# A change to a kernel

A Trainium2 kernel in raw Bass. Each change is traced through the code before it is run; then its result is given, and at the end why.

## The inputs

From the reference program:

~~~python
D_MODEL = 1024
BATCH = 1
SEQ = 2048
DEPTH = 1
DEC_BATCH = 8
DEC_SEQ = 16
PAST_LEN = 512
CHUNK = 64
HEAD_DIM = 64
N_FOX_HEADS = 8
FOX_WIDTH = N_FOX_HEADS * HEAD_DIM
SSM_CH_PER_GROUP = 16
SSM_GROUPS = 16
SSM_WIDTH = SSM_GROUPS * SSM_CH_PER_GROUP
SSM_STATE = 64
N_MEM_HEADS = 4
MEM_WIDTH = N_MEM_HEADS * HEAD_DIM
N_MEM = 256
MIX_WIDTH = FOX_WIDTH + SSM_WIDTH + MEM_WIDTH
Q_BLOCK = 128
EPS = 1e-6
IN_SIZES = (FOX_WIDTH, FOX_WIDTH, FOX_WIDTH, FOX_WIDTH, N_FOX_HEADS, SSM_WIDTH, SSM_WIDTH, MEM_WIDTH, MEM_WIDTH)
IN_COLS = 4 * FOX_WIDTH + N_FOX_HEADS + 2 * SSM_WIDTH + 2 * MEM_WIDTH
kernel_name = "hybrid_fox_s5_memory_stream_step"
~~~

The reference program's inputs, by name, type and shape:

~~~text
x_prompt: float32 [1, 2048, 1024]
x_sample: float32 [8, 16, 1024]
mem_prompt: float32 [1, 256, 1024]
cache_fox_k: float32 [1, 8, 512, 8, 64]
cache_fox_v: float32 [1, 8, 512, 8, 64]
cache_fox_logf: float32 [1, 8, 512, 8]
state_ssm_re: float32 [1, 8, 16, 64]
state_ssm_im: float32 [1, 8, 16, 64]
cache_mem_k: float32 [1, 8, 256, 4, 64]
cache_mem_v: float32 [1, 8, 256, 4, 64]
norm_g: float32 [1, 1024]
w_in: float32 [1, 1024, 3080]
b_forget: float32 [1, 8]
fox_q_norm: float32 [1, 64]
fox_k_norm: float32 [1, 64]
ssm_a_re: float32 [1, 16, 64]
ssm_a_im: float32 [1, 16, 64]
ssm_log_dt: float32 [1, 16]
ssm_b_re: float32 [1, 16, 64, 16]
ssm_b_im: float32 [1, 16, 64, 16]
ssm_c_re: float32 [1, 16, 16, 64]
ssm_c_im: float32 [1, 16, 16, 64]
ssm_d: float32 [1, 16, 16]
w_glu: float32 [1, 256, 256]
b_glu: float32 [1, 256]
mem_norm: float32 [1, 1024]
w_mem_kv: float32 [1, 1024, 512]
mem_q_norm: float32 [1, 64]
mem_k_norm: float32 [1, 64]
w_out: float32 [1, 1024, 1024]
~~~

## The kernel

This version passes the check below. Parts that the changes do not touch are left out, as marked.

~~~python
from contextlib import ExitStack
import numpy as np
import concourse.bass as bass
from concourse import mybir
P = 128
D_MODEL = 1024
KC = D_MODEL // P
SEQ = 2048
DEC_BATCH = 8
DEC_SEQ = 16
TOKENS = SEQ + DEC_BATCH * DEC_SEQ
TILES = TOKENS // P
PROMPT_TILES = SEQ // P
PAST = 512
HD = 64
FOX_HEADS = 8
FOX = FOX_HEADS * HD
GROUPS = 16
CH = 16
SSM = GROUPS * CH
STATE = 64
MEM_HEADS = 4
MEM = MEM_HEADS * HD
N_MEM = 256
EPS = 1e-6
MASKED = -1e30
C_FQ, C_FK, C_FV, C_FG = 0, FOX, 2 * FOX, 3 * FOX
C_FF = 4 * FOX
C_SU = C_FF + FOX_HEADS
C_SG = C_SU + SSM
C_MQ = C_SG + SSM
C_MG = C_MQ + MEM
C_END = C_MG + MEM
# ... lines 34 to 36 left out
ALU = mybir.AluOpType
ACT = mybir.ActivationFunctionType
AX = mybir.AxisListType
class Names:
    pass
class Place:
    def __init__(self, nc, stack, prefix, keeper=None):
        self.nc, self.stack, self.prefix, self.sems = nc, stack, prefix, [] if keeper is None else keeper.sems
        if keeper is None:
            stack.callback(self.clear)
    def clear(self):
        if self.sems:
            self.nc.clear_and_free_semaphores(self.sems)
            self.nc.all_engine_barrier()
    def sb(self, name, shape, dt=F32):
        return self.stack.enter_context(self.nc.sbuf_tensor(f"{self.prefix}_{name}", shape, dt))
    def ps(self, name, shape, dt=F32):
        return self.stack.enter_context(self.nc.psum_tensor(f"{self.prefix}_{name}", shape, dt))
    def sem(self, name):
        self.sems.append(self.nc.alloc_semaphore(name=f"{self.prefix}_{name}"))
        return self.sems[-1]
def fl(ap):
    return ap.bitcast(F32)
PASSES = ("state", "keys", "values", "queries", "memkv", "memq", "gate")
COLUMNS = {"state": ((C_FF, FOX_HEADS + 2 * SSM),), "keys": ((C_FK, FOX),), "values": ((C_FV, FOX),),
           "queries": ((C_FQ, FOX),), "memq": ((C_MQ, 2 * MEM),), "gate": ((C_FG, FOX),), "memkv": ((0, 2 * MEM),)}
HEADS = {"keys": FOX_HEADS, "queries": FOX_HEADS, "memq": MEM_HEADS, "memkv": MEM_HEADS}
ROOM = 26624
CONSTS = 8
GATED = {"state": SSM, "memq": MEM, "gate": FOX}
WIDE = 512 + FOX_HEADS
MEM_TILE = TILES
PARTS = ((0, 3), (3, 6), (6, 8))
SPLIT = ("keys", "queries", "memkv", "memq")
LOADED = 7
class Room:
    def __init__(self, ap):
        self.ap, self.at = ap, 0
    def take(self, *dims, rows=P, at=None):
        n = int(np.prod(dims))
        if at is None:
            at, self.at = self.at, self.at + n
        flat = self.ap[0:rows, at:at + n]
        names = "abcde"[:len(dims)]
        if len(dims) == 1:
            return flat
        return flat.rearrange(f"p ({' '.join(names)}) -> p {' '.join(names)}", **dict(zip(names, dims)))
def projection_visits():
    items = []
    for p in PASSES:
        tiles = [PROMPT_TILES] + list(range(PROMPT_TILES)) if p != "memkv" else [MEM_TILE, MEM_TILE + 1]
        for n, t in enumerate(tiles):
            items.append((p, t, True))
            if p == "state" and n in (7, 12):
                items.append((p, MEM_TILE + (n == 12), False))
    visits = [(p, t, j) for j, (p, t, product) in enumerate(items) if product]
    return items, visits
# ... lines 94 to 98 left out
    def slot(v):
        if behind and v >= behind[0][0]:
            order.extend(behind.pop(0)[1])
# ... lines 102 to 136 left out
    def __init__(self):
        self.steps = {}
    def put(self, slot, *step):
        self.steps.setdefault(slot, []).append(step)
        return slot
    def listed(self, shift=0):
        return [self.steps.get(n, []) for n in range(max(self.steps) + 1)]
LEVELS = (SEQ // 16).bit_length() - 1
PREP_TAIL = 1 + 4 + 6 + 2 + 12 + 12
SCAN = [(True, k) for k in range(LEVELS)] + [(False, k) for k in range(LEVELS - 2, -1, -1)]
# ... lines 147 to 243 left out
def sample_steps(s, start):
    PERIOD = 9
# ... lines 246 to 273 left out
ROW_M = 3 * P // 4
def before_attention(nc, K, D, I, O):
    items, visits = projection_visits()
    NV = len(visits)
# ... lines 278 to 293 left out
    def upto(v, passes, each=1):
        return sum(each if isinstance(each, int) else each[p] for p, _, _ in visits[:max(v + 1, 0)] if p in passes)
    def heads_upto(v):
        return upto(v, HEADS)
    def gates_upto(v):
        return upto(v, GATED)
    def turns_upto(v):
        return upto(v, ("state",) + tuple(HEADS))
    def plains_upto(v):
        return upto(v, ("values", "memkv"))
    def turn_bank(v):
        p = visits[v][0]
        if p in ("keys", "queries"):
            return v % 2
        return 0 if p == "state" or p in HEADS else None
    def turned_before(v):
        return max((turns_upto(w) for w in range(v) if turn_bank(w) == turn_bank(v)), default=0)
    g_banks = [([0, 1], [2, 3])[v % 2] if p == "state" else [v % 3] for v, (p, _, _) in enumerate(visits)]
    def visit_before(v):
        return max((w for w in range(v) if set(g_banks[w]) & set(g_banks[v])), default=None)
    def same_pass_parity(v, passes):
        return upto(v - 1, passes)
# ... lines 316 to 320 left out
    NX = sum(1 for p, _, _ in items if p == "state")
    def split_upto(j):
        return sum(1 for p, _, product in items[:max(j + 1, 0)] if p == "state" and product)
    def turned_loads(j):
        return sum(1 for i in range(NX, j + 1) if i % 2 == j % 2)
    def low_loads(v):
        return sum(1 for w in range(TILES, v + 1) if w % 3 == v % 3 and visits[w][0] not in SPLIT)
    def low_made(j):
        return sum(1 for p, _, _ in items[NX:max(j + 1, NX)] if p in SPLIT)
# ... lines 330 to 348 left out
    def stored_upto(v, b):
        return sum(len(natural_of[w]) for w in range(v + 1) if w % 2 == b)
    def turned_stored_upto(v, b):
        return sum(1 for w in range(v + 1) if w % 2 == b and visits[w][0] in HEADS)
    L = 16
    PAIRS = GROUPS // 2
    NB = SEQ // L
    NBS = NB + DEC_BATCH
    J = TOKENS // 8
    NS = PAIRS * DEC_BATCH
# ... lines 359 to 361 left out
    ROUND = 12582912.0
    RE, IM = 0, 1
    CHUNK = GROUPS // 4 * J
    C = FOX_HEADS
    NG = TILES * C
    NSC = DEC_BATCH * C
    T = DEC_SEQ
    KT = PAST // P
    HP, MP = FOX_HEADS // 2, MEM_HEADS // 2
    MROWS = MEM_HEADS * T
    KEYS = PAST + T
    TILE = 2 * T
    with ExitStack() as stack:
# ... lines 375 to 390 left out
        stage = a.sb("stage", [P, 2, FOX])
# ... lines 392 to 411 left out
        s_wh, s_wl, s_wpart = a.sem("w_hi"), a.sem("w_lo"), a.sem("w_part")
# ... lines 413 to 430 left out
        scan, before = r.take(2, PAIRS, NBS, at=scan_at), r.take(2, PAIRS, NBS, at=scan_at + 2 * PAIRS * NBS)
# ... lines 432 to 455 left out
        NA, NB_LOADS, NC_LOADS, NLOAD = 2 + 2, 2 + 1, 4, 1 + 2
# ... lines 457 to 487 left out
        def keys_read(b):
            return 3 * (b + 1), 2 * (b + 1)
        def ys(k):
            return u[:, 4 * k:4 * k + 4, :].rearrange("p g j -> p (g j)")
        def s5_done(eng):
            eng.wait_ge(s_stored, 16 * S5_STORES)
        def sync_program(sp):
            for what, *n in order:
                if what == "weights_in":
# ... lines 497 to 500 left out
                    if n[0]:
                        sp.wait_ge(s_wl, KC * (n[0] - 1) + c + 1)
                    for c0, m in COLUMNS[p]:
                        sp.dma_start(raw[:, c, at:at + m], w[c * P:(c + 1) * P, c0:c0 + m]).then_inc(s_w[c], 16)
# ... lines 505 to 588 left out
                if what == "second":
                    v = n[0]
                    for kind, at, m, dst in natural_of[v]:
# ... lines 592 to 595 left out
                        if kind == "plain":
                            sp.wait_ge(s_pstage, plains_upto(v))
                        sp.dma_start(dst, stage[:, v % 2, at:at + m]).then_inc(s_out[v % 2], 16)
                if what == "turn" and visits[n[0]][0] in HEADS:
                    v = n[0]
# ... lines 601 to 675 left out
                def keys_in(b, f):
                    if f < KT:
                        sp.dma_start(kc[:, f, :], D.cache_k[b, f * P:(f + 1) * P, :]).then_inc(s_kload[f], 16)
                    else:
                        sp.dma_start(mk[:, :, :], D.cache_mk[b, :, :].rearrange("(k p) c -> p k c", p=P)).then_inc(s_kload[f], 16)
                def values_in(b):
                    sp.dma_start(vc[:, :, :], D.cache_v[b, :, :].rearrange("(k p) c -> p k c", p=P)).then_inc(s_vload, 16)
                    sp.dma_start(mv[:, :, :], D.cache_mv[b, :, :].rearrange("(k p) c -> p k c", p=P)).then_inc(s_vload, 16)
                    sp.dma_start(vn[0:T, :], D.o_v_s[b * T:(b + 1) * T, :]).then_inc(s_vload, 16)
                def decay_in(b):
                    sp.dma_start(dec[0:FOX_HEADS, :], D.decay_s[b, :, :]).then_inc(s_dload, 16)
# ... lines 687 to 717 left out
        def tensor_program(pe):
            X = nc.tensor
            for what, *n in order:
# ... lines 721 to 733 left out
                if what == "product":
# ... lines 735 to 758 left out
                    for c, h in steps:
# ... lines 760 to 768 left out
                        if fresh and h == 0:
                            pe.wait_ge(s_wl, KC * pass_of[p] + c + 1)
                        x = (xh[:, v % 2, c, :], xl[:, v % 3, c, :])[h]
                        for ws in ((wh, wl), (wh,))[h]:
# ... lines 773 to 999 left out
        def scalar_program(act):
            F = nc.scalar.activation
            act.dma_start(gains[:, 0, :], I["norm_g"][0].rearrange("(c p) -> p c", p=P), allow_slow_non_contiguous=True)\
                .then_inc(s_norm, 16)
            for what, *n in order:
                if what == "weights":
# ... lines 1006 to 1012 left out
                    for c in range(1 if (k, part) == (0, 0) else PARTS[part][0], PARTS[part][1]):
# ... lines 1014 to 1018 left out
                        F(wh[:, c, 0:m], raw[:, c, 0:m], ACT.Copy,
                          scale=gains[:, int(p == "memkv"), c:c + 1]).then_inc(s_wh, 1)
                if what == "square" or what == "x" and n[0]:
                    j = n[0]
# ... lines 1023 to 1026 left out
                if what == "x":
# ... lines 1028 to 1033 left out
                    for h in range(2):
                        act.wait_ge(s_xt, 2 * j + h + 1)
                        if items[j][2]:
                            F(xh[:, item_visit[j] % 2, 4 * h:4 * h + 4, :], xt_ps[h][:, :, :], ACT.Copy).then_inc(s_xth, 1)
                        F(xu[:, j % 2, 4 * h:4 * h + 4, :], xt_ps[h][:, :, :], ACT.Copy).then_inc(s_xu, 1)
                        if j == 0 and h == 0:
                            act.wait_ge(s_norm, 16)
                            act.wait_ge(s_w[0], 16)
                            F(wh[:, 0, 0:WIDE], raw[:, 0, 0:WIDE], ACT.Copy, scale=gains[:, 0, 0:1]).then_inc(s_wh, 1)
                if what == "split":
                    j = n[0]
# ... lines 1045 to 1049 left out
                if what == "first":
# ... lines 1051 to 1074 left out
                    if p == "values":
                        F(stage[:, v % 2, :], src[:, :], ACT.Copy, scale=rstd[:, t:t + 1]).then_inc(s_pstage, 1)
                    if p == "memkv":
                        F(stage[:, v % 2, MEM:2 * MEM], src[:, MEM:2 * MEM], ACT.Copy,
                          scale=rstd[:, t:t + 1]).then_inc(s_pstage, 1)
                if what == "turn":
# ... lines 1081 to 1085 left out
                    if p in HEADS:
                        m = HEADS[p] // 2
                        act.wait_ge(s_tout[v % 2], 16 * turned_stored_upto(v - 1, v % 2))
                        F(turned[:, v % 2, 0:m, :].bitcast(F32R), tr_ps[b][:, 0:m, :], ACT.Copy).then_inc(s_hi, 1)
                    if p == "state":
                        for c in range(2):
                            F(K_su[:, c, :, t * 16:t * 16 + 16], tr_ps[b][:, c, :].rearrange("p (j s) -> p s j", s=8),
                              ACT.Copy)
                        F(K_sg[:, :, :, t * 16:t * 16 + 16].rearrange("p c s j -> p c j s"),
                          tr_ps[b][:, 2:4, :].rearrange("p c (j s) -> p c j s", s=8), ACT.Copy).then_inc(s_tev, 1)
                if what == "s5_exp":
                    act.wait_ge(s_aload, 16 * NA)
# ... lines 1098 to 1103 left out
                if what == "s5_wbt_read":
                    g = n[0]
                    act.wait_ge(s_wbt, g + 1)
                    F(wbt[:, g, :, :, :].rearrange("p a b c -> p (a b c)"), b_ps[g % 2][:, :], ACT.Copy).then_inc(s_mats, 1)
                if what == "s5_square":
                    k = n[0]
# ... lines 1110 to 1130 left out
                if what == "decay_high":
                    act.wait_ge(s_dsum, 1)
                    F(dparts[:, 0, :].bitcast(F32R), b_ps[0][:, 0:P], ACT.Copy).then_inc(s_dhi, 1)
                if what == "smp_keys_read" and n[1] % 2 == 0:
                    b, f = n
# ... lines 1136 to 1141 left out
                    else:
                        F(mkt.rearrange("p h k -> p (h k)"), t_ps[0][:, :], ACT.Copy).then_inc(s_kread_a, 1)
                if what == "smp_exp":
                    b = n[0]
# ... lines 1146 to 1151 left out
                if what == "smp_probs_read":
                    b = n[0]
                    act.wait_ge(s_pturn, 2 * b + 1)
                    act.wait_ge(s_pv, 2 * b)
                    F(pt.rearrange("p k q -> p (k q)"), s_ps[:, :], ACT.Copy).then_inc(s_pread, 1)
                if what == "smp_out":
                    b = n[0]
                    act.wait_ge(s_pv, 2 * b + 2)
                    act.wait_ge(s_rden, 2 * b + 2)
                    act.wait_ge(s_wide, 32 * b)
                    F(out, s_ps[:, 0:P], ACT.Copy, scale=rdens[:, 0:1]).then_inc(s_sout, 1)
                    F(mout, n_ps[0:MROWS, 0:P], ACT.Copy, scale=mrden[0:MROWS, 0:1]).then_inc(s_mout, 1)
        def vector_program(dve):
            V = nc.vector
            steps = [0]
            def do(ins):
                steps[0] += 1
                ins.then_inc(s_dve, 1)
                dve.wait_ge(s_dve, steps[0])
            def mul(o, x, y):
                do(V.tensor_tensor(o, x, y, ALU.mult))
            def cmul(o_re, o_im, x_re, x_im, y_re, y_im, p, q):
                mul(p, x_re, y_re)
                mul(q, x_im, y_im)
                do(V.tensor_tensor(o_re, p, q, ALU.subtract))
                mul(p, x_re, y_im)
                mul(q, x_im, y_re)
                do(V.tensor_tensor(o_im, p, q, ALU.add))
            def preparation():
# ... lines 1181 to 1213 left out
                def by_pair(x):
                    return x[:, 0:PAIRS * CH].rearrange("p (g q) -> p g q", g=PAIRS)
# ... lines 1216 to 1255 left out
                QP = PAIRS // 2
# ... lines 1257 to 1298 left out
            for what, *n in order:
                if what == "attention":
                    K.begin[3](dve, n[0])
                if what == "weights":
# ... lines 1303 to 1309 left out
                    for c in range(1 if (k, part) == (0, 0) else PARTS[part][0], PARTS[part][1]):
                        dve.wait_ge(s_wh, KC * k + c + 1)
                        V.scalar_tensor_tensor(wl[:, c, 0:m], raw[:, c, 0:m], gains[:, int(p == "memkv"), c:c + 1],
                                               fl(wh[:, c, 0:m]), ALU.mult, ALU.subtract).then_inc(s_wl, 1)
                if what == "x":
                    j = n[0]
# ... lines 1316 to 1319 left out
                    for h in range(2 if items[j][2] else 0):
# ... lines 1321 to 1323 left out
                        V.tensor_tensor(xl[:, v % 3, 4 * h:4 * h + 4, :], xu[:, j % 2, 4 * h:4 * h + 4, :],
                                        fl(xh[:, v % 2, 4 * h:4 * h + 4, :]), ALU.subtract).then_inc(s_xtl, 1)
                        if j == 0 and h == 0:
                            dve.wait_ge(s_norm, 16)
                            dve.wait_ge(s_wh, 1)
                            V.scalar_tensor_tensor(wl[:, 0, 0:WIDE], raw[:, 0, 0:WIDE], gains[:, 0, 0:1], fl(wh[:, 0, 0:WIDE]),
                                                   ALU.mult, ALU.subtract).then_inc(s_wl, 1)
                if what == "split" and items[n[0]][0] in SPLIT:
                    j = n[0]
# ... lines 1333 to 1336 left out
                    for h in range(2):
                        dve.wait_ge(s_split_hi, 2 * (j - NX) + h + 1)
                        V.tensor_tensor(xl[:, v % 3, 4 * h:4 * h + 4, :], xu[:, j % 2, 4 * h:4 * h + 4, :],
                                        fl(xh[:, v % 2, 4 * h:4 * h + 4, :]), ALU.subtract).then_inc(s_split_lo, 1)
                if what == "first":
                    v = n[0]
# ... lines 1343 to 1395 left out
                if what == "turn" and visits[n[0]][0] in HEADS:
# ... lines 1397 to 1399 left out
                    V.tensor_tensor(turned[:, v % 2, m:2 * m, :].bitcast(F32R), tr_ps[turn_bank(v)][:, 0:m, :],
                                    turned[:, v % 2, 0:m, :], ALU.subtract).then_inc(s_tev, 1)
                if what == "s5_prep":
                    next(prepared)
# ... lines 1404 to 1492 left out
                if what == "decay_logf":
                    dve.wait_ge(s_ln, 1)
                    V.scalar_tensor_tensor(lf, K.logits[:, :], 0.0, dabs, ALU.min, ALU.subtract).then_inc(s_lf, 1)
                if what == "decay_prefix" and n[0] == 0:
                    dve.wait_ge(s_lf, 1)
# ... lines 1498 to 1517 left out
                if what == "decay_scan_sample":
                    dve.wait_ge(s_rows, 1)
                    dve.wait_ge(s_ones, 5)
                    dve.wait_ge(s_dback, 16 * (1 + DEC_BATCH))
                    V.tensor_tensor_scan(ssum, sones, srows, 0.0, ALU.mult, ALU.subtract).then_inc(s_sum, 1)
                if what == "smp_turned":
                    dve.wait_ge(s_turn0, n[0] + 1)
# ... lines 1525 to 1576 left out
        def gpsimd_program(pool):
            G = nc.gpsimd
# ... lines 1579 to 1656 left out
    def __init__(self, n, head, kind, first):
        self.n, self.head, self.kind, self.first = n, head, kind, first
        self.blocks = first + TILES_EACH if kind == "fox" else N_MEM // P
        self.scores = [(k, max(k - first, 0) if kind == "fox" else 0) for k in range(self.blocks)]
        if kind == "fox":
            self.tops = [[(i, k, min(4, first + i + 1 - k), 0)] for i in range(TILES_EACH) for k in range(0, first + i + 1, 4)]
        else:
            self.tops = [[(i, 0, self.blocks, 0), (i + 1, 0, self.blocks, self.blocks)] for i in range(0, TILES_EACH, 2)]
TILES_EACH = 4
UNITS = (("fox", 0), ("fox", 4), ("mem", 0), ("mem", 4), ("fox", 8), ("fox", 12))
CYCLE, TOGETHER = 4, 1
HOOKS = 3
EARLY = 4
LEAD = (6, 6, 5, 5, 5, 5)
W_CHUNKS = (0, 4, 1, 5, 2, 6, 3, 7)
W_AT = (17, 20, 23, 26, 29, 32, 35, 38, 41, 44, 47, 50, 53, 56, 59, 62)
def attention_units():
    return [Unit(len(UNITS) * head + i, head, kind, first)
            for head in range(FOX_HEADS) for i, (kind, first) in enumerate(UNITS)]
class Sums:
    def __init__(self, units, scores):
        self.done = {"pool": 0, "vector": 0}
        self.step, self.at, self.source, self.both = {}, {}, {}, {}
        where = {(u.n, k): b for b, (u, k, _) in enumerate(scores)}
        halves = 0
        for u in units:
            mine = [k for k, _ in u.scores if u.blocks > 8 and k in (2, 3, 6, 10)]
            for engine, ks in (("pool", [k for k, _ in u.scores if k not in mine]), ("vector", mine)):
# ... lines 1685 to 1715 left out
        before = upto
# ... lines 1717 to 1764 left out
RING = 6
RING_EARLY = 5
class Ring:
    def __init__(self, hooks, order):
        self.at, self.before = {}, {}
        held, taken = {}, {}
        entries = [(x, RING_EARLY) for h in hooks for x in h] + [(x, RING) for x in order]
        for n, ((what, i, *_), slots) in enumerate((x, m) for x, m in entries if x[0] in ("scores", "top", "row", "den")):
            slot = min(range(slots if n >= 3 * RING_EARLY else RING_EARLY), key=lambda s: taken.get(s, -1))
            self.at[what, i], self.before[what, i] = slot, held.get(slot)
            held[slot], taken[slot] = (what, i), n
        self.rest, self.last = sorted(range(RING), key=taken.get), held
PAIRS = PROMPT_TILES // 2
HALF = KC // 2
ONE = (("a", "A11", "B11"), ("b", "A11", "T1"), ("a", "A12", "B21"), ("b", "A12", "B22"))
PAIR = (("a", "A11", "B11"), ("b", "S2", "T2"), ("c", "S1", "T1"), ("a", "A12", "B21"), ("d", "S3", "T3"),
        ("c", "S4", "B22"), ("d", "A22", "T4"))
LEFT = tuple(a for _, a, _ in PAIR)
def products_upto(q, j):
    return j + 1 if q == 0 else len(ONE) + len(PAIR) * (q - 1) + j + 1
def halves_upto(q, name):
    return ("A11", "A12").index(name) + 1 if q == 0 else 2 + len(LEFT) * (q - 1) + LEFT.index(name) + 1
def sums_upto(q, i):
    return 2 + 3 * (q - 1) + i + 1
def y_upto(q, i):
    return i + 1 if q == 0 else 2 + 4 * (q - 1) + i + 1
def attention_and_output(nc, K, D, w_out):
    NPAIR = FOX_HEADS // 2
    MQ = SEQ // 2
    SLOTS = 16
    LANE = HD + 2
    EACH = TILES_EACH
    FULL = ROW_M + EACH
    NU = len(UNITS)
# ... lines 1799 to 1804 left out
    SCORES, ALL = len(scores), len(units)
    joined = [sum(1 for u in units[:n + 1] if u.kind == "fox") for n in range(ALL)]
    def head_end(head):
        return score_end[NU * (head + 1)]
    with ExitStack() as stack:
# ... lines 1810 to 1832 left out
            over.sb("before", [P, 2 * FOX + 2 * MEM])
# ... lines 1834 to 1848 left out
        FOX_PAIRS, MEM_PAIRS = PROMPT_TILES // 2, MQ // P // 2
        out = a.sb("out", [P, 2, FOX_PAIRS + MEM_PAIRS, P])
        qa, ka, qb, kb = [], [], [], []
        raw_over = {}
        for k, of, x in zip(("qa", "ka", "qb", "kb"), (qa, ka, qb, kb), K.first_head):
            with ExitStack() as same:
                if k in ("ka", "kb"):
                    raw_over[k] = Place(nc, same, "attn", K.place).sb(f"raw_{k}", [P, SEQ])
            of += [x, a.sb(f"{k}1", list(x.shape), F32R)]
        w_hi = [K.first_head[c // 2][:, c % 2 * D_MODEL:(c % 2 + 1) * D_MODEL] for c in range(KC)]
        with ExitStack() as same:
            w_lo = Place(nc, same, "attn", K.place).sb("w_lo", [P, KC, D_MODEL], F32R)
        w_raw, s_w = a.sb("w_raw", [P, KC, D_MODEL]), [a.sem(f"w{c}") for c in range(HALF)]
        with ExitStack() as same:
            t2_lo = Place(nc, same, "attn", K.place).sb("t2_lo", [P, HALF, 512], F32R)
        t2_raw, sums_raw = a.sb("t2_raw", [P, HALF, 512]), a.sb("sums_raw", [P, 3, 512])
        stage, w_stage = sums_raw[:, 0:2, :], sums_raw[:, 2, :]
        v_ps = [a.ps(f"pv{i}", [P, EACH, P]) for i in range(2)]
        late_ps = [a.ps(f"s{i}", [P, 4, P]) for i in range(RING_EARLY, RING)]
        ring_ps = [a.ps(f"s{i}", [P, 4, P]) for i in range(RING_EARLY)] + late_ps
        s_fill, s_load = [a.sem(f"fill{h}") for h in range(2)], [a.sem(f"load{h}") for h in range(2)]
        s_mx, s_top, s_neg, s_row, s_rowc = (a.sem(k) for k in ("top_scores", "top", "negmax", "row", "row_copied"))
        s_score, s_exp, s_pv, s_copy = (a.sem(k) for k in ("scores", "exp", "values", "out_copied"))
        s_addp, s_addv, s_den, s_denr, s_rden = (a.sem(k) for k in ("added_p", "added_v", "den", "den_read", "rden"))
        s_store = [a.sem(f"stored{h}") for h in range(2)]
        s_vload = [a.sem(f"values_loaded{h}") for h in range(2)]
        LOADS, VLOADS, STORES, FILLS = 7, 8, 4, (3, 6)
        s_gather = a.sem("gather")
        added = {"pool": s_addp, "vector": s_addv}
# ... lines 1878 to 1885 left out
        raw |= {k: sums_raw[:, i, :] for i, k in enumerate(("S1", "S2", "S3"))}
        raw = {k: x.rearrange("p (c t) -> p c t", c=HALF) for k, x in raw.items()}
        part = out[:, 1, 0:4, :].rearrange("p j t -> p (j t)")
        xt_ps = [ring_ps[i] for i in ring.rest[0:4]]
        y_ps = {k: x[:, :, :].rearrange("p c t -> p (c t)")
                for k, x in zip("acbd", [ring_ps[i] for i in ring.rest[4:6]] + v_ps)}
        right = {"B11": (lambda c: (w_hi[c][:, 0:512], w_lo[:, c, 0:512])),
                 "T1": (lambda c: (w_hi[c][:, 512:], w_lo[:, c, 512:])),
                 "B21": (lambda c: (w_hi[c + HALF][:, 0:512], w_lo[:, c + HALF, 0:512])),
                 "B22": (lambda c: (w_hi[c + HALF][:, 512:], w_lo[:, c + HALF, 512:])),
                 "T2": (lambda c: (t2_hi[:, c, :], t2_lo[:, c, :])),
                 "T3": (lambda c: (t34_hi[:, 0, c, :], t34_lo[:, 0, c, :])),
                 "T4": (lambda c: (t34_hi[:, 1, c, :], t34_lo[:, 1, c, :]))}
        t_parts = [(t2_raw[:, 2 * i:2 * i + 2, :], t2_hi[:, 2 * i:2 * i + 2, :], t2_lo[:, 2 * i:2 * i + 2, :])
                   for i in range(2)]
        t_parts += [(t34_raw[:, k, 2 * i:2 * i + 2, :], t34_hi[:, k, 2 * i:2 * i + 2, :], t34_lo[:, k, 2 * i:2 * i + 2, :])
                    for k in range(2) for i in range(2)]
        s_wh, s_wl, s_w_out = a.sem("w_hi"), a.sem("w_lo"), a.sem("w_out")
        s_t, s_t_out, s_t_in, s_th, s_tl, s_tlv = (a.sem(k) for k in ("t", "t_out", "t_in", "t_hi", "t_lo", "t_lo_v"))
        t_ready = {"T2": (s_tl, 2), "T3": (s_tlv, 2), "T4": (s_tlv, 4)}
        s_tail = [a.sem(f"tail{i}") for i in range(4)]
        TAILS = (0, 0, 1, 1, 2, 3)
        s_in, s_ssm, s_xin = ([a.sem(f"{k}{i}") for i in range(2)] for k in ("in", "ssm", "x"))
        s_yst = K.s_yst
        s_mix, s_xt, s_middle, s_raw, s_hi, s_lo = (a.sem(k) for k in ("mix", "mix_turned", "middle", "raw", "hi", "lo"))
        s_fold = a.sem("fold")
        s_g, s_y, s_part, s_sum, s_add = (a.sem(k) for k in ("g", "y", "part", "sum", "add"))
        TAIL = NU * (FOX_HEADS - 1)
        def tile_of(o):
            return o - 1 if o else PROMPT_TILES
        def place_of(o):
            return (o + 1) % 2 if o else 0, (o + 1) // 2
        def tail_group(t):
            m = t - MQ // P
            return UNITS.index(("fox", t // EACH * EACH)), UNITS.index(("mem", m // EACH * EACH)) if m >= 0 else None
        def emptied(what, i):
            return {"scores": (s_exp, i + 1), "top": (s_top, i + 1), "row": (s_rowc, i + 1), "den": (s_denr, i + 1)}[what]
        def folds_upto(o):
            return 2 * o
        def load_queries_keys(sp, head):
            h, rows = head % 2, slice(head * HD, (head + 1) * HD)
            def load(dst, src):
                sp.dma_start(dst, src).then_inc(s_load[h], 16)
# ... lines 1929 to 1942 left out
            def vload(dst, src):
                sp.dma_start(dst, src).then_inc(s_vload[h], 16)
# ... lines 1945 to 1954 left out
        def store_lane(sp, dst, head, h, first_tile, pair, n, lane):
            rows, at = slice(head * HD, (head + 1) * HD), pair if dst is D.fox_t else FOX_PAIRS + pair
            tiles = dst[rows, (h * first_tile + 2 * pair) * P:(h * first_tile + 2 * (pair + n)) * P]
            return sp.dma_start(tiles.rearrange("d (j l t) -> l d j t", l=2, t=P)[lane],
                                out[lane * HD:(lane + 1) * HD, h, at:at + n, :])
        def store_tail(sp, d):
            head, h, i, u = FOX_HEADS - 1, 1, FOX_HEADS // 2 - 1, units[TAIL + d]
            sp.wait_ge(s_copy, TAIL + d + 1)
            for lane in range(2):
                if u.kind == "fox":
                    store_lane(sp, D.fox_t, head, h, 0, u.first // 2, EACH // 2, lane).then_inc(s_tail[TAILS[d]], 16)
                else:
                    store_lane(sp, D.mem_t, i, h, MQ // P, u.first // 2, EACH // 2, lane).then_inc(s_tail[TAILS[d]], 16)
# ... lines 1968 to 1991 left out
        def load_ssm(sp, o):
            t = tile_of(o)
            i, q = place_of(o)
            name = ("A12", "A22")[i]
            if q == i:
                sp.wait_ge(s_score, SCORES)
            else:
                sp.wait_ge(s_lo, halves_upto(q - 1, name))
            sp.dma_start(raw[name][:, 0:SSM // P, :], D.ssm[:, t * P:(t + 1) * P].rearrange("(c p) t -> p c t", p=P))\
                .then_inc(s_ssm[i], 16)
        def store_w(sp, n):
            cols = slice(n % 2 * 512, (n % 2 + 1) * 512)
            sp.wait_ge(s_wh, n + 1)
            sp.dma_start(D.w_hi[W_CHUNKS[n // 2]][:, cols], w_stage).then_inc(s_w_out, 16)
        def load_x(sp, q):
            if q == 0:
                sp.wait_ge(s_pv, head_end(FOX_HEADS - 2))
                sp.dma_start(x_even[:, 0, :], D.xs).then_inc(s_xin[0], 16)
            else:
                if q == 1:
                    sp.wait_ge(s_score, score_end[TAIL + UNITS.index(("mem", EACH)) + 1])
                else:
                    sp.wait_ge(s_y, y_upto(q - 2, 1 if q == 2 else 3))
                if q == 2:
                    sp.wait_ge(s_pv, SCORES)
                sp.dma_start(x_in[q % 2][:, :, :], D.x[2 * (q - 1) * P:2 * q * P, :].rearrange("(u p) d -> p u d", p=P))\
                    .then_inc(s_xin[q % 2], 16)
        def store_y(sp, q):
            sp.wait_ge(s_y, y_upto(q, 2 if q else 1))
            sp.dma_start(D.y[2 * (q - 1) * P:(2 * q - 1) * P, :] if q else D.ys, y[:, 0, :]).then_inc(s_yst[0], 16)
        def store_y_half(sp, q, i):
            sp.wait_ge(s_y, y_upto(q, 3 if i == 0 else 1))
            cols = slice(i * 512, (i + 1) * 512)
            sp.dma_start(D.y[(2 * q - 1) * P:2 * q * P, cols], y[:, 1, cols]).then_inc(s_yst[1], 16)
        def store(sp, head):
            h, i = head % 2, head // 2
            sp.wait_ge(s_copy, NU * (head + 1))
            for lane in range(2):
                store_lane(sp, D.fox_t, head, h, 0, 0, FOX_PAIRS, lane).then_inc(s_store[h], 16)
                store_lane(sp, D.mem_t, i, h, MQ // P, 0, MEM_PAIRS, lane).then_inc(s_store[h], 16)
        def sync_begin(sp):
            sp.wait_ge(K.s_cleared, 1)
            sp.sem_inc(K.s_entered, 1)
            sp.wait_ge(*K.end_sample)
            for end in K.end_turned:
                sp.wait_ge(*end)
            load_values(sp, 0)
        def sync_program(sp):
# ... lines 2040 to 2045 left out
            for c in range(KC):
                sp.dma_start(w_raw[:, c, :], w_out[c * P:(c + 1) * P, :]).then_inc(s_w[c % HALF], 16)
            for h in range(FOX_HEADS):
                sp.dma_start(D.fox[SEQ:, h * HD:(h + 1) * HD].rearrange("(b t) d -> b t d", t=DEC_SEQ),
# ... lines 2050 to 2053 left out
            for head in range(2, FOX_HEADS):
                load_queries_keys(sp, head)
                load_values(sp, head)
                store(sp, head - 2)
                for x in order:
                    if x[0] == "w_out" and head - 1 == W_AT[x[1]] // (head_end(0) // CYCLE):
                        store_w(sp, x[1])
                if head - 2 < HALF:
                    sp.wait_ge(s_t, 4 * (head - 1))
                    for k in range(2):
                        sp.dma_start(D.t34[k, head - 2], stage[:, k, :]).then_inc(s_t_out, 16)
            store(sp, FOX_HEADS - 2)
            sp.wait_ge(s_score, head_end(FOX_HEADS - 2))
            sp.wait_ge(s_w_out, 16 * 2 * KC)
            for c in range(KC):
                sp.dma_start(fl(w_hi[c]), D.w_hi[c]).then_inc(s_w[c % HALF], 16)
            load_x(sp, 0)
            store_tail(sp, 0)
            load_mix(sp, 0)
            store_tail(sp, 1)
            load_mix(sp, 1)
            store_tail(sp, 2)
            store_tail(sp, 3)
            load_x(sp, 1)
            store_tail(sp, 4)
            load_ssm(sp, 0)
            load_ssm(sp, 2)
            sp.wait_ge(s_pv, SCORES - SLOTS // 2)
            for engine in ("pool", "vector"):
                sp.wait_ge(added[engine], max([0] + [n for b, (e, _, n) in sums.step.items()
                                                     if e == engine and b < SCORES - SLOTS // 2]))
            sp.wait_ge(s_t_out, 16 * 2 * HALF)
            for k in range(2):
                sp.dma_start(t34_raw[:, k, :, :], D.t34[k].rearrange("c p n -> p c n")).then_inc(s_t_in, 16)
# ... lines 2088 to 2110 left out
        def tensor_begin(pe, n):
            if n == 0:
                pe.wait_ge(K.s_cleared, 1)
                pe.sem_inc(K.s_entered, 1)
                pe.wait_ge(*K.end_turns)
                pe.wait_ge(*K.end_sample_read)
            tensor_steps(pe, hooks[n])
        def tensor_program(pe):
            tensor_steps(pe, order)
        def tensor_steps(pe, steps):
            X = nc.tensor
            for what, s, *rest in steps:
# ... lines 2123 to 2215 left out
                if what == "product":
# ... lines 2217 to 2219 left out
                    if q == 0 and j == 0:
                        pe.wait_ge(s_wl, 2 * KC)
                        for c in range(HALF):
                            pe.wait_ge(s_w[c], 16 * 4)
# ... lines 2224 to 2260 left out
        def scalar_program(act):
            act.wait_ge(K.s_cleared, 1)
            act.sem_inc(K.s_entered, 1)
            act.wait_ge(*K.end_sample)
            act.wait_ge(*K.end_split)
            scalar_steps(act, [("row", 0)] + order)
        def scalar_steps(act, steps):
            F = nc.scalar.activation
            for what, s, *rest in steps:
# ... lines 2270 to 2285 left out
                if what == "copied":
                    u = units[s]
                    h = u.head % 2
                    act.wait_ge(s_pv, score_end[s + 1])
                    if s % NU == 0 and u.head >= 2:
                        act.wait_ge(s_store[h], (u.head // 2) * (16 * STORES))
                    if s == 0:
                        act.wait_ge(*K.end_products)
                    at = u.first // 2 + (FOX_PAIRS if u.kind == "mem" else 0)
                    F(out[:, h, at:at + EACH // 2, :], v_ps[s % 2][:, 0:EACH // 2, :], ACT.Copy).then_inc(s_copy, 1)
                if what == "w_split":
                    c, cols = W_CHUNKS[s // 2], slice(s % 2 * 512, (s % 2 + 1) * 512)
                    act.wait_ge(s_t, 4 * (c % HALF + 1))
                    if s:
                        act.wait_ge(s_wl, s)
                        act.wait_ge(s_w_out, 16 * s)
                    F(w_stage.bitcast(F32R), w_raw[:, c, cols], ACT.Copy).then_inc(s_wh, 1)
                if what == "t_split":
                    i = s
                    act.wait_ge(s_t, 4 * HALF)
                    if i < 2:
                        act.wait_ge(s_score, head_end(FOX_HEADS - 2))
                    else:
                        act.wait_ge(s_t_in, 32)
                        act.wait_ge(s_pv, SCORES)
                        act.wait_ge(s_den, ALL)
                    F(t_parts[i][1], t_parts[i][0], ACT.Copy).then_inc(s_th, 1)
                if what == "middle":
                    act.wait_ge(s_xt, 2)
                    act.wait_ge(s_score, SCORES)
                    F(raw["A12"][:, SSM // P:, :], xt_ps[1][:, 0:MEM // P, :], ACT.Copy).then_inc(s_middle, 1)
                if what == "halves":
                    q, name = s, rest[0]
# ... lines 2319 to 2338 left out
                    else:
                        act.wait_ge(s_g, products_upto(q - 1, LEFT.index(name)))
                    F(hi[name], xt_ps[0][:, :, :] if (q, name) == (0, "A11") else raw[name], ACT.Copy).then_inc(s_hi, 1)
                if what == "part":
                    q = s
# ... lines 2344 to 2346 left out
                    else:
                        act.wait_ge(s_add, 4 * (q - 2) + 1)
                        act.wait_ge(s_sum, sums_upto(q - 1, 0))
                    F(part, y_ps["a"], ACT.Copy).then_inc(s_part, 1)
        def gpsimd_program(pool):
            G = nc.gpsimd
# ... lines 2353 to 2363 left out
            def gated(o):
                u = o % 2
                pool.wait_ge(s_in[u], 16 * 4 * (o // 2 + 1))
                if o == 0:
                    for at in (fox_in[u], mem_in[u]):
                        G.tensor_tensor(at[:, 0, :], at[:, 0, :], at[:, 1, :], ALU.mult).then_inc(s_mix, 1)
                else:
                    t = tile_of(o)
                    pool.wait_ge(s_rden, TAIL + max(d for d in tail_group(t) if d is not None) + 1)
                    for at, by, n in ((fox_in[u], rfox, FOX_HEADS), (mem_in[u], rmem, MEM_HEADS)):
                        g = at[:, 1, :].rearrange("p (h d) -> p h d", d=HD)
                        G.tensor_tensor(g, g, by[:, t, :][:, :, None].to_broadcast([P, n, HD]), ALU.mult).then_inc(s_mix, 1)
            for what, s, *rest in order:
                if what == "add":
                    add(nc.gpsimd, pool, s, "pool")
                if what == "t_sums":
                    c = s
                    b11, b12, b21, b22 = (w_raw[:, k, cols] for k in (c, c + HALF)
                                          for cols in (slice(0, 512), slice(512, 1024)))
                    pool.wait_ge(s_w[c], 32)
                    if c:
                        pool.wait_ge(s_t_out, 32 * c)
                    G.tensor_tensor(stage[:, 0, :], b22, b12, ALU.subtract).then_inc(s_t, 1)
                    pool.wait_ge(s_t, 4 * c + 1)
                    G.tensor_tensor(b12, b12, b11, ALU.subtract).then_inc(s_t, 1)
                    G.tensor_tensor(t2_raw[:, c, :], stage[:, 0, :], b11, ALU.add).then_inc(s_t, 1)
                    pool.wait_ge(s_t, 4 * c + 3)
                    G.tensor_tensor(stage[:, 1, :], b21, t2_raw[:, c, :], ALU.subtract).then_inc(s_t, 1)
                if what == "w_low":
                    c, cols = W_CHUNKS[s // 2], slice(s % 2 * 512, (s % 2 + 1) * 512)
                    pool.wait_ge(s_wh, s + 1)
                    G.tensor_tensor(w_lo[:, c, cols], w_raw[:, c, cols], w_stage, ALU.subtract).then_inc(s_wl, 1)
                if what == "t_low_early":
                    i = s
                    pool.wait_ge(s_th, i + 1)
                    G.tensor_tensor(t_parts[i][2], t_parts[i][0], fl(t_parts[i][1]), ALU.subtract).then_inc(s_tl, 1)
                if what == "gated":
                    gated(s)
            for o in range(1, 5):
                gated(o)
            for q in range(1, PAIRS + 1):
                x = x_in[q % 2]
                pool.wait_ge(s_xin[q % 2], 16 * (q // 2 + 1))
                pool.wait_ge(s_part, q)
# ... lines 2408 to 2438 left out
        def vector_begin(dve, n):
            if n == 0:
                dve.wait_ge(K.s_cleared, 1)
                dve.sem_inc(K.s_entered, 1)
                dve.wait_ge(*K.end_sample)
                nc.vector.tensor_copy(identr[:, :], K.ident[:, :]).then_inc(K.s_early_fill, 1)
                nc.vector.tensor_copy(causr[:, :], K.causal[:, :]).then_inc(K.s_early_fill, 1)
                nc.vector.memset(fl(negmax[:, :, :]), 0.0).then_inc(K.s_early_fill, 1)
                dve.wait_ge(K.s_early_fill, 3 + 3)
            vector_steps(dve, hooks[n])
        def vector_program(dve):
            dve.wait_ge(*K.end_split)
            vector_steps(dve, order)
        def vector_steps(dve, steps):
            V = nc.vector
            for what, s, *rest in steps:
# ... lines 2455 to 2501 left out
                if what == "fold":
# ... lines 2503 to 2505 left out
                    if q == 1:
                        dve.wait_ge(s_score, SCORES)
                        dve.wait_ge(s_t_out, 16 * 2 * HALF)
                    V.tensor_tensor(raw["S1" if i else "A11"], xt_ps[2 * i][:, :, :],
                                    fox_in[u][:, 0, :].rearrange("p (c t) -> p c t", t=P), ALU.mult).then_inc(s_fold, 1)
                    V.tensor_tensor(raw["A22" if i else "A12"][:, SSM // P:, :], xt_ps[2 * i + 1][:, 0:MEM // P, :],
                                    mem_in[u][:, 0, :].rearrange("p (c t) -> p c t", t=P), ALU.mult).then_inc(s_fold, 1)
                if what == "raw":
# ... lines 2514 to 2518 left out
                    if i == 1:
                        dve.wait_ge(s_raw, 4 * (q - 1) + 1)
                        V.tensor_tensor(raw["S2"], raw["S1"], raw["A11"], ALU.subtract).then_inc(s_raw, 1)
                    if i == 2:
                        dve.wait_ge(s_raw, 4 * (q - 1) + 2)
                        V.tensor_tensor(raw["S3"], raw["A22"], raw["S2"], ALU.subtract).then_inc(s_raw, 1)
                    if i == 3:
                        dve.wait_ge(s_ssm[0], 16 * (q + 1))
                        V.tensor_tensor(raw["S4"], raw["A12"], raw["S2"], ALU.subtract).then_inc(s_raw, 1)
                if what == "halves":
                    q, name = s, rest[0]
# ... lines 2530 to 2532 left out
                if what == "t_low":
                    dve.wait_ge(s_th, s + 1)
                    V.tensor_tensor(t_parts[s][2], t_parts[s][0], fl(t_parts[s][1]), ALU.subtract).then_inc(s_tlv, 1)
                if what == "first_sum":
                    dve.wait_ge(s_g, products_upto(0, 0))
# ... lines 2538 to 2556 left out
                if what == "y":
# ... lines 2558 to 2573 left out
                    cols = slice(h * 512, (h + 1) * 512)
                    V.tensor_tensor(y[:, u, cols], y_ps[at], x_in[q % 2][:, u, cols], ALU.add).then_inc(s_y, 1)
        K.begin = sync_begin, tensor_begin, None, vector_begin
        return sync_program, tensor_program, scalar_program, vector_program, gpsimd_program
def build(nc, I, O):
    K, D = Names(), Names()
    with ExitStack() as stack:
        a = Place(nc, stack, "all")
        def scratch(name, shape):
            return nc.dram_tensor("scratch_" + name, shape, F32).ap()
        D.q, D.k = scratch("q", (2, FOX, TOKENS)), scratch("k", (2, FOX, TOKENS))
        D.mq, D.mk = scratch("mq", (2, MEM, TOKENS)), scratch("mk", (2, MEM, N_MEM))
        D.q_s, D.mq_s = scratch("q_s", (P, FOX)), scratch("mq_s", (P, MEM))
        D.decay, D.decay_s = scratch("decay", (2, FOX_HEADS, SEQ)), scratch("decay_s", (DEC_BATCH, FOX_HEADS, PAST + DEC_SEQ))
        D.fox_gate, D.mem_gate = scratch("fox_gate", (TOKENS, FOX)), scratch("mem_gate", (TOKENS, MEM))
        D.fox, D.mem = scratch("fox", (TOKENS, FOX)), scratch("mem", (TOKENS, MEM))
        D.t34 = scratch("t34", (2, KC // 2, P, 512))
        D.w_hi = scratch("w_hi", (KC, P, D_MODEL))
        D.fox_t, D.mem_t = scratch("fox_t", (FOX, SEQ)), scratch("mem_t", (MEM, SEQ))
        D.wide, D.mwide = scratch("wide", (DEC_BATCH, P, P)), scratch("mwide", (DEC_BATCH, MEM_HEADS * DEC_SEQ, P))
        D.ssm = scratch("ssm", (SSM, TOKENS))
        D.xt, D.sg = scratch("xt", (TILES + 2, 2, P, KC, P)), scratch("sg", (P, 2, 8, TOKENS // 8))
        D.ssm_in, D.ssm_out = scratch("ssm_in", (8, SSM, TOKENS // 8)), scratch("ssm_out", (8, SSM, TOKENS // 8))
        x, xs = I["x_prompt"].rearrange("b s d -> (b s) d"), I["x_sample"].rearrange("b s d -> (b s) d")
        D.x, D.xs = x, xs
        D.y = O["y_prompt"].rearrange("b s d -> (b s) d")
        D.ys = O["y_sample"].rearrange("b s d -> (b s) d")
        D.cache_k = I["cache_fox_k"][0].rearrange("b t h d -> b t (h d)")
        D.cache_v = I["cache_fox_v"][0].rearrange("b t h d -> b t (h d)")
        D.cache_mk = I["cache_mem_k"][0].rearrange("b t h d -> b t (h d)")
        D.cache_mv = I["cache_mem_v"][0].rearrange("b t h d -> b t (h d)")
        D.cache_logf = I["cache_fox_logf"][0]
        D.o_k = O["fox_k_prompt"].rearrange("l b t h d -> (l b t) (h d)")
        D.o_v = O["fox_v_prompt"].rearrange("l b t h d -> (l b t) (h d)")
        D.o_k_s = O["fox_k_sample"].rearrange("l b t h d -> (l b t) (h d)")
        D.o_v_s = O["fox_v_sample"].rearrange("l b t h d -> (l b t) (h d)")
        D.o_logf = O["fox_logf_prompt"].rearrange("l b t h -> (l b t) h")
        D.o_logf_s = O["fox_logf_sample"].rearrange("l b t h -> (l b t) h")
        D.o_mk = O["mem_k_prompt"].rearrange("l b t h d -> (l b t) (h d)")
        D.o_mv = O["mem_v_prompt"].rearrange("l b t h d -> (l b t) (h d)")
        mem = I["mem_prompt"].rearrange("b s d -> (b s) d")
        def rows_of(t):
            if t < PROMPT_TILES:
                return x[t * P:(t + 1) * P, :]
            return xs if t == PROMPT_TILES else mem[(t - MEM_TILE) * P:(t - MEM_TILE + 1) * P, :]
        D.rows_of = rows_of
# ... lines 2620 to 2630 left out
        def _(pool):
            gpsimd_first(pool)
            K.rest += attention_and_output(nc, K, D, I["w_out"][0])
            K.rest[4](pool)
        @block.sync
        def _(sp):
            sync_first(sp)
            K.rest[0](sp)
        @block.tensor
        def _(pe):
            tensor_first(pe)
            K.rest[1](pe)
        @block.scalar
        def _(act):
            scalar_first(act)
            K.rest[2](act)
        @block.vector
        def _(dve):
            vector_first(dve)
            K.rest[3](dve)
_INS = ["x_prompt", "x_sample", "mem_prompt", "cache_fox_k", "cache_fox_v", "cache_fox_logf",
# ... lines 2652 to 2655 left out
_OUTS = [("y_prompt", (1, SEQ, D_MODEL)), ("y_sample", (DEC_BATCH, DEC_SEQ, D_MODEL)),
# ... lines 2657 to 2664 left out
def kernel(**inputs):
    import concourse.bacc as bacc
    from concourse.bass_utils import run_bass_kernel_spmd
    nc = bacc.Bacc("TRN2", target_bir_lowering=False, num_devices=1)
    arrays = {f"in_{n}": np.ascontiguousarray(inputs[n]) for n in _INS}
    ins = {n: nc.dram_tensor(f"in_{n}", arrays[f"in_{n}"].shape, F32, kind="ExternalInput").ap() for n in _INS}
    outs = {n: nc.dram_tensor(f"out_{n}", shape, F32, kind="ExternalOutput").ap() for n, shape in _OUTS}
    build(nc, ins, outs)
    r = run_bass_kernel_spmd(nc, [arrays], core_ids=[0])
    return tuple(r.results[0][f"out_{n}"] for n, _ in _OUTS)
~~~

## The check

Each version is built for the chip and then run in the instruction-level simulator with its race detector on. The run must end, and the outputs must be finite and agree with the reference within bounds. A version can fail by a data race, a semaphore race, a deadlock, NaN or inf, wrong values, a read of memory that it has not written, or a refusal by the build. The simulator fills memory that was never written with NaN and refuses most reads of bytes that still belong to an earlier tile.

## Change 1, to the kernel above

~~~diff
--- before.py
+++ after.py
@@ -1669,7 +1669,7 @@
 EARLY = 4
 LEAD = (6, 6, 5, 5, 5, 5)
 W_CHUNKS = (0, 4, 1, 5, 2, 6, 3, 7)
-W_AT = (17, 20, 23, 26, 29, 32, 35, 38, 41, 44, 47, 50, 53, 56, 59, 62)
+W_AT = (18, 20, 27, 29, 31, 38, 40, 42, 49, 51, 53, 60, 62, 64, 71, 73)
 def attention_units():
     return [Unit(len(UNITS) * head + i, head, kind, first)
             for head in range(FOX_HEADS) for i, (kind, first) in enumerate(UNITS)]
@@ -1861,8 +1861,8 @@
         w_raw, s_w = a.sb("w_raw", [P, KC, D_MODEL]), [a.sem(f"w{c}") for c in range(HALF)]
         with ExitStack() as same:
             t2_lo = Place(nc, same, "attn", K.place).sb("t2_lo", [P, HALF, 512], F32R)
-        t2_raw, sums_raw = a.sb("t2_raw", [P, HALF, 512]), a.sb("sums_raw", [P, 3, 512])
-        stage, w_stage = sums_raw[:, 0:2, :], sums_raw[:, 2, :]
+        t2_raw, sums_raw = a.sb("t2_raw", [P, HALF, 512]), a.sb("sums_raw", [P, 4, 512])
+        stage, w_stage = sums_raw[:, 0:2, :], [sums_raw[:, 2 + i, :] for i in range(2)]
         v_ps = [a.ps(f"pv{i}", [P, EACH, P]) for i in range(2)]
         late_ps = [a.ps(f"s{i}", [P, 4, P]) for i in range(RING_EARLY, RING)]
         ring_ps = [a.ps(f"s{i}", [P, 4, P]) for i in range(RING_EARLY)] + late_ps
@@ -1900,7 +1900,7 @@
                    for i in range(2)]
         t_parts += [(t34_raw[:, k, 2 * i:2 * i + 2, :], t34_hi[:, k, 2 * i:2 * i + 2, :], t34_lo[:, k, 2 * i:2 * i + 2, :])
                     for k in range(2) for i in range(2)]
-        s_wh, s_wl, s_w_out = a.sem("w_hi"), a.sem("w_lo"), a.sem("w_out")
+        s_wh, s_wl, s_w_out = a.sem("w_hi"), a.sem("w_lo"), [a.sem(f"w_out{i}") for i in range(2)]
         s_t, s_t_out, s_t_in, s_th, s_tl, s_tlv = (a.sem(k) for k in ("t", "t_out", "t_in", "t_hi", "t_lo", "t_lo_v"))
         t_ready = {"T2": (s_tl, 2), "T3": (s_tlv, 2), "T4": (s_tlv, 4)}
         s_tail = [a.sem(f"tail{i}") for i in range(4)]
@@ -2002,7 +2002,7 @@
         def store_w(sp, n):
             cols = slice(n % 2 * 512, (n % 2 + 1) * 512)
             sp.wait_ge(s_wh, n + 1)
-            sp.dma_start(D.w_hi[W_CHUNKS[n // 2]][:, cols], w_stage).then_inc(s_w_out, 16)
+            sp.dma_start(D.w_hi[W_CHUNKS[n // 2]][:, cols], w_stage[n % 2]).then_inc(s_w_out[n % 2], 16)
         def load_x(sp, q):
             if q == 0:
                 sp.wait_ge(s_pv, head_end(FOX_HEADS - 2))
@@ -2064,7 +2064,8 @@
                         sp.dma_start(D.t34[k, head - 2], stage[:, k, :]).then_inc(s_t_out, 16)
             store(sp, FOX_HEADS - 2)
             sp.wait_ge(s_score, head_end(FOX_HEADS - 2))
-            sp.wait_ge(s_w_out, 16 * 2 * KC)
+            for i in range(2):
+                sp.wait_ge(s_w_out[i], 16 * KC)
             for c in range(KC):
                 sp.dma_start(fl(w_hi[c]), D.w_hi[c]).then_inc(s_w[c % HALF], 16)
             load_x(sp, 0)
@@ -2296,10 +2297,10 @@
                 if what == "w_split":
                     c, cols = W_CHUNKS[s // 2], slice(s % 2 * 512, (s % 2 + 1) * 512)
                     act.wait_ge(s_t, 4 * (c % HALF + 1))
-                    if s:
-                        act.wait_ge(s_wl, s)
-                        act.wait_ge(s_w_out, 16 * s)
-                    F(w_stage.bitcast(F32R), w_raw[:, c, cols], ACT.Copy).then_inc(s_wh, 1)
+                    if s >= 2:
+                        act.wait_ge(s_wl, s - 1)
+                        act.wait_ge(s_w_out[s % 2], 16 * (s // 2))
+                    F(w_stage[s % 2].bitcast(F32R), w_raw[:, c, cols], ACT.Copy).then_inc(s_wh, 1)
                 if what == "t_split":
                     i = s
                     act.wait_ge(s_t, 4 * HALF)
@@ -2392,7 +2393,7 @@
                 if what == "w_low":
                     c, cols = W_CHUNKS[s // 2], slice(s % 2 * 512, (s % 2 + 1) * 512)
                     pool.wait_ge(s_wh, s + 1)
-                    G.tensor_tensor(w_lo[:, c, cols], w_raw[:, c, cols], w_stage, ALU.subtract).then_inc(s_wl, 1)
+                    G.tensor_tensor(w_lo[:, c, cols], w_raw[:, c, cols], w_stage[s % 2], ALU.subtract).then_inc(s_wl, 1)
                 if what == "t_low_early":
                     i = s
                     pool.wait_ge(s_th, i + 1)
~~~

### Trace

1. The diff in order.
 - `W_AT`: sixteen new cycle numbers.
 - `sums_raw`: from `[P, 3, 512]` to `[P, 4, 512]`; `w_stage` becomes a list of slices 2 and 3.
 - `s_w_out`: a list of two semaphores.
 - `store_w`: reads `w_stage[n % 2]` and increments `s_w_out[n % 2]`.
 - sync tail: waits for `16 * KC` on each of the two.
 - `w_split`: waits only from `s >= 2`, on `s_wl >= s - 1` and `s_w_out[s % 2] >= 16 * (s // 2)`, and writes `w_stage[s % 2]`.
 - `w_low`: subtracts `w_stage[s % 2]`.

2. `W_AT` on the sync queue. Scores per head are 4+8+2+2+12+16 = 44, so `head_end(0) // CYCLE` is 11. The new values divided by 11 give 1,1,2,2,2,3,3,3,4,4,4,5,5,5,6,6. The loop `for head in range(2, FOX_HEADS)` makes `head - 1` run 1..6, so all sixteen stores are issued; the last two go out at head 7. This assumes one order entry per `w_out` index; `attention_order` is left out, but the list length stays 16.

3. Overwriting a stage slot. Split 0 writes slot 0 and split 1 writes slot 1, with no earlier split there. Split 2 writes slot 0: its readers are `w_low` 0 and store 0. It waits `s_wl >= 1`, which `w_low` 0 meets, and `s_w_out[0] >= 16`, which store 0 meets. Split 3 waits `s_wl >= 2` and `s_w_out[1] >= 16`. Split 8 waits 7 and `s_w_out[0] >= 64`, stores 0, 2, 4, 6. Split 15 waits 14 and `s_w_out[1] >= 112`, stores 1 through 13, seven of them. Every count names exactly the last user of the slot.

4. Could two stores in flight share a semaphore, so that a partial sum meets a wait? The Trainium skill's DMA page says each in-flight slot needs its own semaphore, since engines of two transfers may mix their increments. Store n+2 waits `s_wh >= n + 3`, which split n+2 raises only after it saw store n complete on the same semaphore. Thus each semaphore has at most one store outstanding; adjacent stores n and n+1 may overlap, but on different semaphores. The wait `16 * KC` = 128 equals eight stores each.

5. Reads of the slots. `store_w(n)` and `w_low` n both wait `s_wh >= n + 1`. Only ACT increments `s_wh`, and its queue is FIFO, so the value n+1 means split n has written. With two slots, ACT may be one split ahead, but that one writes the other slot. `w_low` s also writes `w_lo`, which was placed over `w_raw`; it overwrites only chunk c, half `cols`, already read by split s. A split running ahead reads another half or chunk, so no bytes are shared.

6. Does `w_split` still follow the sums on its chunk? `s_t >= 4 * (c % HALF + 1)` is unchanged. Chunks 0,4 need 4; 1,5 need 8; 2,6 need 12; 3,7 need 16. `t_sums` c needs `s_t_out >= 32 * c`, issued at head c+1. First use of 8 is split 4 at cycle 31, whose store is in head 3; the needed t34 store went out at head 2. Split 8 needs 12, hence `s_t_out` 64 from head 3; its own store is at head 5. Split 12 needs 16, hence 96 from head 4; its store is at head 6. No sync instruction stands before something it needs. The place of `t_sums` in the pool order is left out, but each split for a new chunk now comes later than before (31 against 29, 49 against 41, 62 against 53).

7. Can ACT wait for a store that sync cannot reach? In head=h iteration, stores come after `store(sp, h-2)`, which needs all copies of head h-2. Split 4 (cycle 31) waits store 2, in iteration 3, behind the copies of head 1, which ends at cycle 22. Split 7 (42) waits store 5 in iteration 4, behind head 2's copies, ending at 33. Split 10 (53) waits store 8, behind head 3, ending at 44; split 13 (64) waits store 11, behind 55. Each leaves nine cycles. In the old version split 3 (26) waited for store 2, four cycles behind the end at 22. Splits 14 and 15 wait for stores 12 and 13 of iteration 6, before their own iteration. So the margin grows.

8. Do the later stores hold up loads of the next head? Iteration 4 blocks on store 7 until split 42; iteration 5 then loads head 5, which begins at 55. Iteration 6 blocks until 64, and head 7 begins at 77. Within an iteration the loads precede `store_w`. Iteration 7 ends after split 73, and its loads are already issued. No cycle appears.

9. Tail. `w_hi` is reloaded into the first head's buffers after both 128 waits and the head 6 scores; head 6 ends at 77, beyond 73. Every DRAM half is therefore stored before the read. `S3` reuses `sums_raw[:, 2]`, slot 0. Its write follows the fold chain: `load_mix` is issued by sync after the `s_w_out` waits, and the pool's `gated` steps follow. Is `w_low` 14 ahead of `gated` in the pool order? That list is unseen, but product 0 waits `s_wl >= 2 * KC`. Slice 3 has no printed later user.

10. Growth and names. `sums_raw` gains 2048 bytes per partition; the total cannot be formed because many allocations are left out. Any buffer allocated after it would move by 2 KiB, and those lines are partly unseen. The first write of slice 3 is split 1, behind ACT's `end_sample`, `end_split` and, in the first copy, `end_products`; an early write onto live first-phase bytes is thus not shown. `w_out0` and `w_out1` do not collide with `w0`..`w3`. The pool's tensor_tensor has all operands in SBUF, and `w_stage[s % 2].bitcast(F32R)` is the same kind of 2-D view.

11. Weighing. No printed line breaks. The riskiest new access is split s writing slot `s % 2` while store s-1 is still reading; it is closed by the other slot and by `s_w_out[s % 2] >= 16 * (s // 2)` together with `s_wl >= s - 1`. What remains is SBUF room for 2 KiB and the unseen schedule. The forecast is a pass.

Verdict before the run: it passes the check (chance of passing: 84 in 100).

### Result

The version passed the check. It also gave the right result on a Trainium2 chip.

## Why change 1 passed

A near version deadlocked:

~~~text
DeadlockException: Deadlock detected!
simulate(): machine quiescent with 7 timeline(s) still parked — deadlock:
  Core 0: ACT waits for PL, PL waits for ACT.
  Core 0: ACT is stuck at I-15909 (Activation, kernel.py:2303): attn_t (Sem194) is 0 and must be >= 4. PL I-765 (TensorTensor, kernel.py:2387) would add 1, but comes 7 instructions after I-754, where PL is stuck; 15 more instructions would add to it.
  Core 0: PL is stuck at I-754 (TensorTensor, kernel.py:2396): attn_w_hi (Sem189) is 0 and must be >= 1. ACT I-15909 (Activation, kernel.py:2303) would add 1, but ACT is stuck at it; 15 more instructions would add to it.
[cut]
~~~

From that version to this one:

~~~diff
--- before.py
+++ after.py
@@ -1670,5 +1670,5 @@
 LEAD = (6, 6, 5, 5, 5, 5)
 W_CHUNKS = (0, 4, 1, 5, 2, 6, 3, 7)
-W_AT = tuple(11 * head + c for head in range(1, 6) for c in (5, 7, 9)) + (71,)
+W_AT = (18, 20, 27, 29, 31, 38, 40, 42, 49, 51, 53, 60, 62, 64, 71, 73)
 def attention_units():
     return [Unit(len(UNITS) * head + i, head, kind, first)
~~~

The easiest place to break was the first split. `w_split` 0 waits `act.wait_ge(s_t, 4 * (c % HALF + 1))`, which is 4 for chunk 0, and only `t_sums` on Pool adds to `s_t`. `w_low` 0 on Pool waits `s_wh >= 1`, which `w_split` 0 raises. Pool therefore has to meet `t_sums` 0 before `w_low` 0.

The near version differs only in `W_AT`, whose first entry was 16. The message shows the cycle: ACT held with `attn_t` at 0, needing 4; Pool held at I-754 with `attn_w_hi` at 0, needing 1. The first add to `attn_t` stood 7 instructions behind I-754 on Pool, with 15 more after it. All four of `t_sums` 0's increments thus lay behind the blocked `w_low` 0. Starting at 18 puts `w_low` 0 after them; the earlier passing kernel, starting at 17, was protected in the same way. The exact slot of `t_sums` 0 is in left-out lines.

The rule comes from the code and the message: a queue cannot pass a wait whose producer needs work further down that queue.

The two stage slots hold through `s_wl >= s - 1` and `s_w_out[s % 2] >= 16 * (s // 2)`. The near version on a chip: not run.

The trace in hindsight. The forecast was right. Step 6 decided it: the place of `t_sums` was unseen, yet each new-chunk split moved later than in a passing order. Its examples, 31 against 29, 49 against 41 and 62 against 53, recount correctly. They omit split 0, 18 against 17, the very entry that hung at 16, and step 11 ranked the stage slot as riskier.

Steps 2, 3, 4 and 7 recount: 44 scores a head, 11 cycles, sixteen stores, waits of 64, 112 and 128, nine cycles of margin.

Steps 6, 9 and 10 rested on left-out lines. The result settles their doubts about Pool order, the reuse of slice 3 and the 2048 bytes of growth.

To carry over. When a change moves scheduled steps of a split that passes between two engines, check that the first one still lies behind its producer on the queue that also waits for the split's result.
